# A change to a kernel

A Trainium2 kernel in Tile. Each change is traced through the code before it is run; then its result is given, and at the end why.

## The inputs

From the reference program:

~~~python
D_MODEL = 1024
BATCH = 1
SEQ = 512
DEPTH = 1
HEAD_DIM = 64
ROPE_DIM = HEAD_DIM // 4
ROPE_THETA = 500000.0
Q_BLOCK = 128
A_HEADS = 8
A_KV_RANK = 256
A_TOPK_MAX = 256
IDX_HEADS = 8
IDX_DIM = 32
IDX_ROPE = IDX_DIM // 4
B_PATTERNS = ((128, 1), (512, 4), (2048, 16))
B_HEADS_PER_GROUP = 4
B_HEADS = B_HEADS_PER_GROUP * len(B_PATTERNS)
N_EXPERTS = 64
TOP_K = 8
N_GROUPS = 8
TOPK_GROUPS = 4
D_EXPERT = 256
D_SHARED = 256
ROUTED_SCALE = 2.5
MOE_BLOCK = 128
ALPHA = (2.0 * DEPTH) ** 0.25
BETA = (8.0 * DEPTH) ** -0.25
LN_EPS = 1e-5
RMS_EPS = 1e-6
IN_SIZES = (A_HEADS * HEAD_DIM, A_KV_RANK, ROPE_DIM, IDX_HEADS * IDX_DIM, IDX_DIM, IDX_HEADS,
            B_HEADS * HEAD_DIM, B_HEADS * HEAD_DIM, B_HEADS * HEAD_DIM, D_MODEL, D_MODEL)
IN_TOTAL = sum(IN_SIZES)
V_COL_BLOCK = 8
kernel_name = 'hybrid_dsa_dilated_moe_deepnorm'
~~~

The reference program's inputs, by name, type and shape:

~~~text
x: float32 [1, 512, 1024]
positions: int32 [1, 512]
w_in: float32 [1, 1024, 5432]
b_gate: float32 [1, 2048]
g_kv: float32 [1, 256]
w_uk: float32 [1, 256, 8, 48]
w_uv: float32 [1, 256, 8, 64]
w_branch_a: float32 [1, 512, 1024]
w_branch_b: float32 [1, 256, 1024]
w_o: float32 [1, 1024, 1024]
ln1_g: float32 [1, 1024]
ln1_b: float32 [1, 1024]
w_router: float32 [1, 1024, 64]
router_bias: float32 [1, 64]
w1_e: float32 [1, 64, 1024, 256]
w3_e: float32 [1, 64, 1024, 256]
w2_e: float32 [1, 64, 256, 1024]
ws1: float32 [1, 1024, 256]
ws3: float32 [1, 1024, 256]
ws2: float32 [1, 256, 1024]
ln2_g: float32 [1, 1024]
ln2_b: float32 [1, 1024]
~~~

## The kernel

This version passes the check below. Parts that the changes do not touch are left out, as marked.

~~~python
import math
from contextlib import ExitStack
import numpy as np
import concourse.bass as bass
import concourse.tile as tile
from concourse import mybir
F32 = mybir.dt.float32
F32R = mybir.dt.float32r
BF16 = mybir.dt.bfloat16
I32 = mybir.dt.int32
AF = mybir.ActivationFunctionType
OP = mybir.AluOpType
AX = mybir.AxisListType
# ... lines 14 to 23 stand in the diff
REPL = -3.4e38
MAGIC = 12582912.0
TWO_PI = 6.283185307179586
PI_C1 = 6.28125
PI_C2 = float(np.float32(0.0019340515136718750))
PI_C3 = TWO_PI - PI_C1 - PI_C2
PI_LIM = 3.1415925
# ... lines 31 to 37 stand in the diff
NCST1 = _C["ident"][0]
def const_pack():
    c = np.zeros((128, NCST), np.float32)
    p = np.arange(128)[:, None]
    f = np.arange(128)[None, :]
    def put(k, v):
        c[:, _C[k][0]:_C[k][1]] = v
    put("ident", np.eye(128))
    put("cb", np.where(f <= p, 0.0, NEG))
    put("dn", np.concatenate([np.where(f >= p, 0.0, NEG), np.where(f <= p, 0.0, NEG)], 1))
    put("dp", np.concatenate([np.where(f <= p, 0.0, NEG),
                              np.where((f <= p) & ((p - f) % 4 == 0), 0.0, NEG)], 1))
    put("iota1", f + 1.0 + 0.0 * p)
    put("ut", (p <= f) * 1.0)
    g = np.arange(8)
    put("lt", (g[None, :] < g[:, None]).reshape(1, 64) * 1.0)
    e = np.arange(128) % 64
# ... lines 55 to 72 stand in the diff
    f = {k: np.asarray(v) for k, v in i.items()}
    def kp(w):
        k = w.shape[0] // 128
        return np.ascontiguousarray(w.reshape(k, 128, -1).transpose(1, 0, 2))
    x = f["x"][0]
    r = {}
    r["xT"] = kp(np.ascontiguousarray(x.T))
    r["xn"] = kp(x)
    pos = f["positions"][0]
    r["pos"] = np.ascontiguousarray(np.concatenate([pos.reshape(4, 128).T, pos.reshape(128, 4)], 1))
# ... lines 83 to 88 left out
    for j in range(4):
        blocks.append(np.concatenate([ga[:, 256 * j:256 * j + 256], gb[:, 256 * j:256 * j + 256]], 1))
# ... lines 91 to 115 left out
def hybrid_layer_kernel(tc, xT, xn, pos, w_idx, w_blk, w_uk, w_uv, w_ab, w_o, w_r, w_s13, w_s2, w_e, ln, b_gate,
# ... lines 117 to 119 left out
    V, A, T, G = nc.vector, nc.scalar, nc.tensor, nc.gpsimd
    mm = T.matmul
    cpool = es.enter_context(tc.tile_pool(name="cpool", bufs=1))
# ... lines 123 to 132 left out
    dpool = es.enter_context(tc.tile_pool(name="dpool", bufs=1, space=DRAM))
    def page(shape, dt=F32, name="pg"):
        return pages.tile([128] + shape, dt, name=name, tag="g")
    def page_x(shape, dt=F32, name="px"):
        return xtp.tile([128] + shape, dt, name=name, tag="x")
    def t4(shape, dt=F32, name="t4"):
        return w4.tile([128] + shape, dt, name=name, tag="a")
    def t2(shape, dt=F32, name="t2"):
        return w2.tile([128] + shape, dt, name=name, tag="a")
    def small(shape, name, dt=F32, bufs=2):
        return sm.tile([128] + shape, dt, name=name, tag=name, bufs=bufs)
    def pj(name="pj"):
        return ppj.tile([128, 512], F32, name=name, tag="pj")
    def ps_s(name="ps_s"):
        return pss.tile([128, 512], F32, name=name, tag="s")
# ... lines 148 to 153 left out
        for _ in a:
# ... lines 155 to 159 left out
        for _ in g:
# ... lines 161 to 167 left out
    def split_to(hi, lo, raw, eng=None):
        A.copy(hi, raw)
        (eng or V).tensor_tensor(lo, raw, hi, op=OP.subtract)
# ... lines 171 to 188 left out
    def C(k):
        a, b = _C[k]
        return c_t1[:, a:b] if b <= NCST1 else c_all[:, a - NCST1:b - NCST1]
    ident = C("ident")
# ... lines 193 to 195 left out
    ones_b = cpool.tile([128, 128], BF16, name="ones_b")
# ... lines 197 to 202 left out
        nc.sync.dma_start(rb, bass.AP(tensor=rbias.tensor, offset=rbias.offset, ap=[[0, 128], [1, NE]]))
# ... lines 204 to 206 left out
        V.tensor_copy(tok_b, C("tok").rearrange("p (c a) -> p c a", c=4))
        V.memset(ones_b, 1.0)
    def split(raw, n, name="sp", eng=None, own=False):
        a = raw.shape[1]
        sp = page([2, n], F32R, name=name) if own else spp.tile([128, 2, n], F32R, name=name, tag="sp")
        hi = sp[:, 0].rearrange("p (a b) -> p a b", a=a)
        lo = sp[:, 1].rearrange("p (a b) -> p a b", a=a)
        split_to(hi, lo, raw, eng)
        return hi, lo
    def stream(src, K, N, cut=(4, 4), xload=None):
        k = 0
        for n in cut:
# ... lines 219 to 222 left out
            for j in range(0, n, 2):
                m = min(2, n - j)
                hi, lo = split(raw[:, j:j + m], m * N, eng=sp_eng[0])
# ... lines 226 to 232 left out
    def mm3(o_, ah, al, bh, bl, start, stop):
        mm(o_, lhsT=ah, rhs=bh, start=start, stop=False)
        mm(o_, lhsT=ah, rhs=bl, start=False, stop=False)
        mm(o_, lhsT=al, rhs=bh, start=False, stop=stop)
# ... lines 237 to 293 left out
        V.tensor_tensor(ang, ang, kk, op=OP.add)
# ... lines 295 to 297 left out
    def rope(q, H, nf, cos, sin):
        x = q.rearrange("p h (a f) -> p h a f", a=2)
        sh = [128, H, 2, nf]
# ... lines 301 to 303 left out
        V.tensor_tensor(ta, x, cos.unsqueeze(1).unsqueeze(1).broadcast_to(sh), op=OP.mult)
        V.tensor_tensor(tb, x, sin.unsqueeze(1).unsqueeze(1).broadcast_to(sh), op=OP.mult)
        V.tensor_tensor(x[:, :, 0], ta[:, :, 0], tb[:, :, 1], op=OP.subtract)
        V.tensor_tensor(x[:, :, 1], ta[:, :, 1], tb[:, :, 0], op=OP.add)
    def rsqrt(v, n, name):
        i_ = small([n], name + "_i", I32)
        V.tensor_single_scalar(i_, v.bitcast(I32), 1, op=OP.arith_shift_right)
# ... lines 311 to 313 left out
        for it in range(3):
# ... lines 315 to 317 left out
            n_ = small([n], name + f"_n{it}")
# ... lines 319 to 321 left out
    def rsqrt1(v, name):
        i_ = small([1], name + "_i", I32)
        V.tensor_single_scalar(i_, v.bitcast(I32), 1, op=OP.arith_shift_right)
# ... lines 325 to 328 left out
        for it in range(3):
            q_ = small([1], name + f"_q{it}")
            V.scalar_tensor_tensor(q_, r_, vh, r_, op0=OP.mult, op1=OP.mult)
            n_ = small([1], name + f"_n{it}")
# ... lines 333 to 342 left out
    def idx_post():
        for c in range(4):
# ... lines 345 to 360 left out
            for h2 in range(2):
                pt = ps_t(F32R)
# ... lines 363 to 366 left out
            pt = ps_t(F32R)
# ... lines 368 to 372 left out
            pt = ps_t()
# ... lines 374 to 411 left out
        V.tensor_tensor_reduce(out=junk, in0=ckr[:, c], in1=ckr[:, c], scale=1.0, scalar=0.0, op0=OP.mult,
                               op1=OP.add, accum_out=ssq[:, c:c + 1])
    def ckv_norm():
# ... lines 415 to 418 left out
        for r in range(2):
            pt = ps_t()
# ... lines 421 to 425 left out
    def qk_done(dst, off):
        def f(c, ps):
# ... lines 428 to 431 left out
            pt = ps_t()
# ... lines 433 to 470 left out
    def gates(b, src, two=True, nxt=None):
        g_ = page([4, 512], name="gt")
        gt.append(g_)
        def prod(p_, kt, hi, lo, q):
            qs = slice(q * 128, (q + 1) * 128)
            mm3(p_, hi[:, qs], lo[:, qs], xh[kt // 4][:, kt % 4], xl[kt // 4][:, kt % 4], kt == 0, kt == 7)
        def done(q, p_):
            d = 2 * b + q % 2 + (8 if q >= 2 else 0)
            A.activation(g_[:, q], p_, AF.Tanh, scale=0.5, bias=bgh[:, d:d + 1])
# ... lines 480 to 482 left out
    def join(a, b, at):
        for n, _ in enumerate(a):
            yield
            if n >= at:
                next(b, None)
        yield from b
    def fill(s_aq):
        s_uk = Pre(uk_load())
        dst["aq"] = page([4, 512], name="aqT")
# ... lines 492 to 494 left out
        dst["bqk0"] = page([4, 512], name="bqk0")
        yield from proj_tok(s1, 512, x_nat, qk_done(dst["bqk0"], 0), nxt=s2_)
        dst["bq12"] = page([4, 512], name="bq12")
        yield from proj_tok(s2_, 512, x_perm, qk_done(dst["bq12"], 4), nxt=s3)
        dst["bk12"] = page([4, 512], name="bk12")
        s4 = wst(4)
        yield from proj_tok(s3, 512, x_perm, qk_done(dst["bk12"], 4), nxt=s4)
        bv12 = dst["bv12"] = page([4, 512], name="bv12")
        sg.append(wst(6))
        yield from proj_tok(s4, 512, x_perm, lambda c, ps: A.copy(bv12[:, c], ps), nxt=sg[0])
        flush()
    sg = []
    def softmax_rows(p_, n, bias, mx, den, name):
        L = t2([512], name=name)
        V.tensor_tensor_reduce(out=L[:, :n], in0=p_, in1=bias, scale=1.0, scalar=-3.4e38, op0=OP.add, op1=OP.max,
                               accum_out=mx)
        nm = small([1], "nm", bufs=4)
        V.tensor_scalar(nm, mx, -0.125, None, op0=OP.mult)
        A.activation(L[:, :n], L[:, :n], AF.Exp, scale=0.125, bias=nm, accum_out=den)
        return L
    def transpose_rows(L, n, name):
        pt = ps_t()
        for k in range(n // 128):
            T.transpose(pt[:, k * 128:(k + 1) * 128], L[:, k * 128:(k + 1) * 128], ident)
        PT = t2([512], name=name)
# ... lines 520 to 525 stand in the diff
        for c in range(4):
            n = 128 * (c + 1)
            po = ps_o()
            for j in range(4):
                PTs = []
                for hh in range(2):
                    pr = slice(64 * hh, 64 * hh + 64)
                    p_ = ps_s()
                    mm(p_[:, :n], lhsT=aqT[pr, j, c * 128:(c + 1) * 128], rhs=akT[pr, j, :n], start=True, stop=True)
                    mx = small([1], "mx", bufs=4)
                    den = small([1], "den", bufs=4)
                    L = softmax_rows(p_[:, :n], n, selb[c], mx, den, "L")
                    rd = small([1], "rd", bufs=4)
                    V.reciprocal(rd, den)
                    V.tensor_scalar(L[:, :n], L[:, :n], rd, None, op0=OP.mult)
                    PTs.append(transpose_rows(L, n, "PT"))
                    yield
                for k in range(c + 1):
                    for hh in range(2):
                        h = 2 * j + hh
                        mm(po[64 * hh:64 * hh + 64, j * 128:(j + 1) * 128], lhsT=av[:, k, h * 64:(h + 1) * 64],
                           rhs=PTs[hh][:, k * 128:(k + 1) * 128], start=(k == 0), stop=(k == c))
            pov = po.rearrange("p (j q) -> p j q", j=4)
            cc = slice(c * 128, (c + 1) * 128)
            split_to(aoT[0][:, :, cc], aoT[1][:, :, cc], pov)
    st0 = cpool.tile([128, 4, 2, 4], F32, name="st0")
    st1 = cpool.tile([128, 4, 2, 4], F32, name="st1")
    stn = cpool.tile([128, 4, 2, 4], F32, name="stn")
    boT = [None]
    def dilated_attn():
        od = page_x([2, 2, 512], name="od")
        bqk0, bq12, bk12 = dst["bqk0"], dst["bq12"], dst["bk12"]
        for grp in (0, 1):
            stt_ = (st0, st1)[grp]
            for c in range(4):
                po = ps_o()
                cc = slice(c * 128, (c + 1) * 128)
                for j in range(2):
                    PTs = []
                    for hh in range(2):
                        h = 2 * j + hh
                        pr = slice(64 * hh, 64 * hh + 64)
# ... lines 568 to 603 left out
        A.activation(wgt, wgt, AF.Exp, scale=0.125)
# ... lines 605 to 631 left out
    def ab_load(b):
        raw = page([6, 256], name="rab")
        nc.sync.dma_start(raw, w_ab[b])
        lo_ = t4([2, 512], F32R, name="spb")
# ... lines 636 to 639 left out
    def branches(b, src, nxt=None):
        g_ = gt[b]
        hl = next(iter(src))
        for d in range(2):
            ds_ = slice(d * 128, (d + 1) * 128)
            pa, pb = ps_s(), (ps_t() if d == 0 else ps_o())
# ... lines 646 to 662 left out
    def expert_load(q, eid=None, eng=()):
        src = w_e[q:q + 1] if eid is None else w_e[bass.ds(nc.sync.value_load(eid[0:1, bass.ds(q, 1)], min_val=0,
                                                                             max_val=NE - 1), 1)]
# ... lines 666 to 679 left out
    with tc.manual_schedule(engines={mybir.EngineType.SP}):
        drain(proj_tok(Pre(stream(w_idx, 8, 312, NX, xld)), 312, x_nat, idx_done, two=False, nxt=s_ckv, at=AT))
# ... lines 682 to 684 left out
    for _ in range(NF):
# ... lines 686 to 693 left out
    V.tensor_scalar(bgh, bgh, 0.5, None, op0=OP.mult)
    def fill2():
# ... lines 696 to 698 left out
        sg.append(wst(8))
        yield from gates(1, sg[1], nxt=sg[2])
    f2 = fill2()
    for _ in range(N0):
        next(f2)
    weave(dilated_attn(), 35, f2, ND)
    drain(f2)
    def fill3():
        sg.append(wst(9))
        yield from gates(2, sg[2], two=False, nxt=sg[3])
        yield from gates(3, sg[3], two=False)
    mh[:] = [page([8, 256], F32R, name=f"mh{i}") for i in range(2)]
    ml[:] = [page([8, 256], F32R, name=f"ml{i}") for i in range(2)]
# ... lines 712 to 720 left out
    def ln_bcast(i, name, eng=None):
        t_ = page([2, D], name=name)
        (eng or nc.scalar).dma_start(t_, bass.AP(tensor=ln.tensor, offset=ln.offset + 2 * i * D, ap=[[0, 128], [1, 2 * D]]))
        return t_
    def layer_norm(z, gb, o_, name):
        bs = small([2, 6], name + "_bs")
        for i in range(2):
            V.bn_stats(bs[:, i], z[:, i * 512:(i + 1) * 512])
        mv = small([2], name + "_mv")
        V.bn_aggr(mv, bs)
        ve = small([1], name + "_ve")
        V.tensor_scalar(ve, mv[:, 1:2], 1e-5, None, op0=OP.add)
        r_ = rsqrt1(ve, name)
        V.scalar_tensor_tensor(z, z, mv[:, 0:1], gb[:, 0], op0=OP.subtract, op1=OP.mult)
        V.scalar_tensor_tensor(o_, z, r_, gb[:, 1], op0=OP.mult, op1=OP.add)
    wts = {}
    ln1 = ln_bcast(0, "ln1")
    h_sb = [page_x([2, D], name=f"h{i}") for i in range(2)]
    hT = []
# ... lines 740 to 749 stand in the diff
    hz = [h_sb[1 - c // 2][:, c % 2] for c in range(4)]
    OST = (1,2,5,8)
    GA = 2
    FL = (8,2,1,5,0,2,1)
    wo_sp = []
    def wo_pieces():
        for half in range(2):
            for k in (0, 4):
                raw = page([4, 512], name="raw")
                nc.sync.dma_start(raw, w_o[half][:, k:k + 4])
                for j in (0, 2):
                    yield half, k + j, split(raw[:, j:j + 2], 1024, "wo", own=len(wo_sp) >= 5)
    def wo_tile(c):
        ct = slice(c % 2 * 128, c % 2 * 128 + 128)
        ps = [pj() for _ in range(2)]
        src = wo_pieces() if c == 0 else iter(wo_sp)
        for half, k, (hi, lo) in src:
            if c == 0:
                wo_sp.append((half, k, (hi, lo)))
            if k == 0:
                hs = slice(half * 512, (half + 1) * 512)
                xt_ = t2([512], name="xt_")
                nc.scalar.dma_start(xt_, xn[:, c, hs])
            for r in range(2):
                kd = k + r
                mm3(ps[half], mh[c // 2][:, kd, ct], ml[c // 2][:, kd, ct], hi[:, r], lo[:, r], kd == 0,
                    kd == 7)
            if k == 6:
                V.scalar_tensor_tensor(hz[c][:, hs], xt_, ALPHA, ps[half], op0=OP.mult, op1=OP.add)
            yield
    xsel = cpool.tile([128, 4, 4, NE], BF16, name="xsel")
    def route(c):
        cc = slice(c * 128, (c + 1) * 128)
        pl = ps_s()
        for kt in range(8):
            mm(pl[:, :NE], lhsT=hT[c // 2][:, c % 2, kt], rhs=wr_sb[:, kt], start=(kt == 0), stop=(kt == 7))
        yield
        rt = t2([4, NE], name="rt")
        s_, bi, wr_ = rt[:, 0], rt[:, 1], rt[:, 2]
        A.activation(s_, pl[:, :NE], AF.Tanh, scale=0.5)
        V.tensor_scalar(s_, s_, 0.5, 0.5, op0=OP.mult, op1=OP.add)
        V.tensor_tensor(bi, s_, rb, op=OP.add)
# ... lines 792 to 795 left out
        gs = small([8], "gs")
        V.tensor_tensor(gs, g8[:, :, 0], g8[:, :, 1], op=OP.add)
        top = small([8], "top")
        V.max(out=top, in_=gs)
        V.memset(top[:, 4:8], -REPL)
        rk = small([8], "rk")
        V.match_replace(out=rk, in_to_replace=top, in_values=gs, imm_value=REPL)
        V.tensor_scalar(rk, rk, -3.2e38, NEG, op0=OP.is_gt, op1=OP.mult)
        V.tensor_tensor(bg, bg, rk.unsqueeze(2).broadcast_to([128, 8, 8]), op=OP.add)
        e8 = small([8], "e8")
        V.max(out=e8, in_=bi)
        V.match_replace(out=bi, in_to_replace=e8, in_values=bi, imm_value=REPL)
# ... lines 808 to 810 left out
        ws = small([1], "ws")
        V.tensor_reduce(ws, s_, axis=AX.X, op=OP.add)
        V.reciprocal(ws, ws)
        V.tensor_scalar(s_, s_, ws, 2.5, op0=OP.mult, op1=OP.mult)
        V.tensor_copy(xsel[:, c, 1], s_)
        V.tensor_tensor(wr_, s_, xsel[:, c, 1], op=OP.subtract)
        V.tensor_copy(xsel[:, c, 2], wr_)
        V.tensor_tensor(wr_, wr_, xsel[:, c, 2], op=OP.subtract)
        V.tensor_copy(xsel[:, c, 3], wr_)
    def h_rows(c):
        layer_norm(hz[c], ln1, hz[c], "ln1")
        (nc.scalar if HQ else nc.sync).dma_start(hD[c * 128:(c + 1) * 128], hz[c])
        yield
        if c % 2 == 0:
            hT.append(page([2, 8, 128], name=f"hT{c // 2}"))
        for q in range(2):
            pt = ps_t() if q == 0 else ps_o()
            for k in range(4):
                kk_ = 4 * q + k
                T.transpose(pt[:, k * 128:(k + 1) * 128], hz[c][:, kk_ * 128:(kk_ + 1) * 128], ident)
            dst_ = hT[c // 2][:, c % 2, 4 * q:4 * q + 4].rearrange("p k t -> p (k t)")
            if q and c == 3 and HV:
                V.tensor_copy(dst_, pt)
            else:
                A.copy(dst_, pt)
        yield
        ro = route(c)
# ... lines 838 to 847 stand in the diff
        for c in range(4):
            for c2 in range(c + 1):
                mm(pp[:, c * n:(c + 1) * n], lhsT=(ut_b if c2 == c else ones_b), rhs=selx[:, c2], start=(c2 == 0),
# ... lines 851 to 860 stand in the diff
        if qs is None or tw_ is not None:
# ... lines 862 to 892 stand in the diff
        pc = ps_o()
        for c in range(4):
            mm(pc[:, 0:NE], lhsT=ones_b, rhs=xsel[:, c, 0], start=(c == 0), stop=(c == 3))
        for c in range(4):
            mm(pc[:, NE:NE + 2], lhsT=seld[:, c].rearrange("p a e -> p (a e)"), rhs=ones_b[:, 0:2], start=(c == 0),
               stop=(c == 3))
        cn = small([NE + 2], "cn", bufs=1)
        A.copy(cn, pc[:, 0:NE + 2])
        V.memset(cn[:, 0:N_STAT], -1.0)
        own = cn[:, NE:NE + 1]
        b1 = small([NE], "b1", bufs=1)
        V.scalar_tensor_tensor(b1, cn[:, 0:NE], own, C("lte"), op0=OP.is_equal, op1=OP.mult)
        V.scalar_tensor_tensor(b1, cn[:, 0:NE], own, b1, op0=OP.is_gt, op1=OP.add)
        rk = small([1], "rke", bufs=1)
        V.tensor_reduce(rk, b1, axis=AX.X, op=OP.add)
        sc = C("stat")
        V.tensor_scalar(rk, rk, sc[:, 0:1], sc[:, 1:2], op0=OP.mult, op1=OP.add)
        V.tensor_scalar(Pm, C("rq"), rk, None, op0=OP.is_equal)
        ecol = small([1], "ecol", BF16, bufs=1)
# ... lines 912 to 914 left out
        mm(pe[0:1, 0:NE], lhsT=ecol[0:NE], rhs=Pm[0:NE, 0:NE], start=True, stop=True)
        V.tensor_copy(eid, pe[0:1, 0:NE])
        pt = ps_t(BF16, 1024)
        for c in range(4):
            for a in range(2):
                T.transpose(pt[:, (2 * c + a) * 128:(2 * c + a + 1) * 128],
                            xsel[:, c, 2 * a:2 * a + 2].rearrange("p a e -> p (a e)"), identb)
        xT_ = t2([1024], BF16, name="xselT")
        A.copy(xT_, pt)
        yield
        for a in range(2):
            pq = pj()
            for c in range(4):
                mm(pq[:, c * 128:(c + 1) * 128], lhsT=xT_[:, (2 * c + a) * 128:(2 * c + a + 1) * 128], rhs=Pm,
                   start=True, stop=True)
            pv = pq.rearrange("p (c b e) -> p c b e", c=4, b=2)
            if a == 0:
                A.copy(selq, pv[:, :, 0])
                V.tensor_copy(tw[:, :, :, 0], pv[:, :, 1])
# ... lines 934 to 959 stand in the diff
    xgs, xts = {}, {}
    def gather_rows(ii, xg):
        G.indirect_dma_start(out=xg, out_offset=None, in_=hD[:, :],
                             in_offset=bass.IndirectOffsetOnAxis(ap=ii[:, 0:1], axis=0),
# ... lines 964 to 991 stand in the diff
        for n in range(2):
            if n and last:
# ... lines 994 to 1001 stand in the diff
        p_ = pj()
        for kt in range(8):
            mm(p_, lhsT=hT[c // 2][:, c % 2, kt], rhs=s13[kt // 4][:, kt % 4], start=(kt == 0), stop=(kt == 7))
            yield
        si = t2([256], name="si")
        A.activation(si, p_[:, :256], AF.Silu)
        V.tensor_tensor(si, si, p_[:, 256:], op=OP.mult)
        sh_si[c] = si
    def shared_out(c):
        pt = ps_o()
        for f in range(2):
            T.transpose(pt[:, f * 128:(f + 1) * 128], sh_si[c][:, f * 128:(f + 1) * 128], ident)
        at = t2([2, 128], name="ats")
        A.copy(at, pt[:, :256].rearrange("p (f t) -> p f t", f=2))
        yield
        y = t4([D], name="ys")
        for n in range(2):
            py = pj()
            for f in range(2):
# ... lines 1021 to 1027 stand in the diff
        yield from shared_out(0)
        yield from shared(2)
        yield from shared_out(1)
        yield from shared(3)
        yield from shared_out(2)
        yield
        yield from shared_out(3)
    sh_rest = shared_all()
# ... lines 1036 to 1044 stand in the diff
            wts[q] = expert_load(q, None if q < N_STAT else eid)
# ... lines 1046 to 1075 stand in the diff
        for c in range(4):
            for n, _ in enumerate(wo_tile(c)):
                if c and n in (0, 4, 5, 6):
                    next(ch[c - 1], None)
            if c:
                next(ch[c - 1], None)
            for j in WL[c]:
                wts[j] = expert_load(j)
            if c == 0:
                for i in range(2):
                    s13.append(page([4, 512], name=f"s13{i}"))
                    nc.sync.dma_start(s13[i], w_s13[:, 4 * i:4 * i + 4])
                s2.append(page([2, D], name="s2"))
                nc.sync.dma_start(s2[0], w_s2)
        for j in WL[4]:
            wts[j] = expert_load(j)
        xg2 = [page([2, D], name=f"xg{i}") for i in range(GA - 1)]
        for _ in range(PL):
            split_next(G)
        next(ch[3])
        drain(ch[2])
        for x_ in xg2:
            G.memset(x_, 0.0)
        for n in FL[:3]:
            fill_sh(n)
# ... lines 1101 to 1111 stand in the diff
            wts[2] = expert_load(2, None, EG)
# ... lines 1113 to 1126 stand in the diff
        fill_sh(FL[6])
# ... lines 1128 to 1139 stand in the diff
                lists[n - 2] += tile_list(ohs[n - 2], tiles[n - 2], tws)[1:]
# ... lines 1141 to 1215 stand in the diff
                        ph = ps_s()
                        for p_ in range(4):
                            hi, lo = split(w_[p_ // 2].rearrange("p (k n) -> p k n", k=4)[:, 2 * (p_ % 2):][:, :2], 1024)
# ... lines 1219 to 1225 stand in the diff
                            for n_ in range(2):
# ... lines 1227 to 1238 stand in the diff
        V.bn_aggr(mv[:, c], bs)
        V.scalar_tensor_tensor(zs[c], zs[c], mv[:, c, 0:1], ln2[0][:, 0], op0=OP.subtract, op1=OP.mult)
        ve = small([1], "ve2", bufs=4)
        V.tensor_scalar(ve, mv[:, c, 1:2], 1e-5, None, op0=OP.add)
        r_ = rsqrt1(ve, ("ln1", "ln2")[c % 2])
        if c in LG:
            A.activation(zs[c], zs[c], AF.Copy, scale=r_)
            G.tensor_tensor(zs[c], zs[c], ln2[0][:, 1], op=OP.add)
        else:
            V.scalar_tensor_tensor(zs[c], zs[c], r_, ln2[0][:, 1], op0=OP.mult, op1=OP.add)
        nc.sync.dma_start(out[c * 128:(c + 1) * 128], zs[c])
    es.close()
_ORDER = ["xT", "xn", "pos", "w_idx", "w_blk", "w_uk", "w_uv", "w_ab", "w_o", "w_r", "w_s13", "w_s2", "w_e", "ln",
          "b_gate", "g_kv", "rbias", "cst"]
def kernel(**inputs):
# ... lines 1254 to 1258 left out
    for name in _ORDER:
        a = np.ascontiguousarray(packed[name])
        arrays[f"in_{name}_dram"] = a
        args.append(nc.dram_tensor(f"in_{name}_dram", a.shape, mybir.dt.from_np(a.dtype), kind="ExternalInput").ap())
    args.append(nc.dram_tensor("out_0_dram", (S, D), F32, kind="ExternalOutput").ap())
# ... lines 1264 to 1266 left out
    return r.results[0]["out_0_dram"].reshape(1, S, D)
~~~

## The check

Each version is built for the chip and then run in the instruction-level simulator with its race detector on. The run must end, and the outputs must be finite and agree with the reference within bounds. A version can fail by a data race, a semaphore race, a deadlock, NaN or inf, wrong values, a read of memory that it has not written, or a refusal by the build. The simulator fills memory that was never written with NaN and refuses most reads of bytes that still belong to an earlier tile. Tile gives a tile its slot at its first write; tiles of one tag take their slots in the order in which the code first writes them, while other ready work may be reordered; a deadlock over slots is found when the kernel is built.

## Change 1, to the kernel above

~~~diff
--- before.py
+++ after.py
@@ -14,10 +14,21 @@
 PSUM = bass.MemoryType.PSUM
 DRAM = bass.MemoryType.DRAM
 S, D = 512, 1024
+EMPTY = 2048.0
 NE = 64
 N_STAT = 4
-N_SOLO = 2
-N_TILE = N_STAT + N_SOLO + (NE - N_STAT - N_SOLO) // 2
+N_SOLO = 22
+N_PAIR = (NE - N_STAT - N_SOLO) // 2
+def tile_plan():
+    tiles, q, s = [[i] for i in range(N_STAT)], N_STAT, 0
+    for m in range(N_PAIR):
+        tiles.append([q, q + 1])
+        q += 2
+        while s * N_PAIR < (m + 1) * N_SOLO:
+            tiles.append([q])
+            q, s = q + 1, s + 1
+    return tiles
+TILES = tile_plan()
 ALPHA = 2.0 ** 0.25
 NEG = -1.0e30
 FILL = -3.0e38
@@ -31,7 +42,7 @@
 _C = {}
 _n = 0
 for _k, _w in (("cb", 128), ("dn", 256), ("dp", 256), ("ut", 128), ("inv", 8), ("tok", 8),
-               ("ident", 128), ("iota1", 128), ("lt", 64), ("lte", 64), ("rq", 128), ("stat", 3)):
+               ("ident", 128), ("iota1", 128), ("lt", 64), ("lte", 64), ("rq", 128), ("stat", 3), ("cap", 64), ("half", 1)):
     _C[_k] = (_n, _n + _w)
     _n += _w
 NCST = _n
@@ -55,18 +66,21 @@
     put("lte", (np.arange(64)[None, :] < e[:, None]) * 1.0)
     rq = np.zeros(64)
     rq[:N_STAT] = 1000 + np.arange(N_STAT)
-    rq[N_STAT:N_STAT + N_SOLO] = np.arange(N_SOLO)
-    npair = (64 - N_STAT - N_SOLO) // 2
-    m = np.arange(npair)
-    rq[N_STAT + N_SOLO::2] = N_SOLO + m
-    rq[N_STAT + N_SOLO + 1::2] = N_SOLO + 2 * npair - 1 - m
+    solo = [t[0] for t in TILES[N_STAT:] if len(t) == 1]
+    rq[solo] = np.arange(N_SOLO)
+    for m, t in enumerate([t for t in TILES if len(t) == 2]):
+        rq[t] = N_SOLO + m, N_SOLO + 2 * N_PAIR - 1 - m
+    cap = np.full(64, 64.0)
+    cap[solo + list(range(N_STAT))] = 128.0
+    put("cap", cap[None])
+    put("half", np.where(p >= 64, 512.0, 0.0))
     put("rq", np.where((np.arange(128) // 64)[None, :] == (np.arange(128) // 64)[:, None], np.tile(rq, 2)[None], -7.0))
     put("stat", np.stack([np.where(e >= N_STAT, 1.0, 0.0), np.where(e < N_STAT, 1000.0 + e, 0.0), e * 1.0], 1))
     inv = np.float32(500000.0) ** (-np.arange(0, 16, 2, dtype=np.float32) / np.float32(16))
     put("inv", inv.astype(np.float32)[None])
     tok = np.zeros((128, 4, 2), np.float32)
     tok[:, :, 0] = p
-    tok[:, :, 1] = 128.0 * np.arange(4)[None] - 512.0
+    tok[:, :, 1] = 128.0 * np.arange(4)[None] - EMPTY
     put("tok", tok.reshape(128, 8))
     return c
 def pack_inputs(i):
@@ -520,6 +534,7 @@
         A.copy(PT[:, :n], pt[:, :n])
         return PT
     aoT = [None, None]
+    HALF = [slice(0, 64), slice(64, 128)]
     def sparse_attn():
         aoT[:] = [page([4, 512], F32R, name=f"aoT{i}") for i in range(2)]
         aqT = dst["aq"]
@@ -740,10 +755,10 @@
     s13, s2 = [], []
     wr_sb = t2([8, NE], name="wr_sb")
     nc.scalar.dma_start(wr_sb, w_r)
-    pos1 = cpool.tile([128, 4, N_TILE], F32, name="pos1")
+    pos1 = cpool.tile([128, 4, NE], F32, name="pos1")
     pos0 = cpool.tile([128, 4, N_STAT], F32, name="pos0")
     hD = dpool.tile([S, D], F32, name="hD")
-    accD = dpool.tile([S, D], F32, name="accD")
+    accD = dpool.tile([2 * S, D], F32, name="accD")
     HQ = 1
     HV = 1
     YG = 0
@@ -838,10 +853,11 @@
         yield next(ro)
         ya = t4([D], name="ya")
         if YG:
-            G.tensor_scalar(ya, hz[c], ALPHA, None, op0=OP.mult)
+            G.tensor_scalar(ya, hz[c], 0.5 * ALPHA, None, op0=OP.mult)
         else:
-            A.activation(ya, hz[c], AF.Copy, scale=ALPHA)
-        nc.scalar.dma_start(accD[c * 128:(c + 1) * 128], ya)
+            A.activation(ya, hz[c], AF.Copy, scale=0.5 * ALPHA)
+        for a_ in (0, S):
+            nc.scalar.dma_start(accD[a_ + c * 128:a_ + (c + 1) * 128], ya)
         yield from ro
     def places(dst_, selx, n):
         pp = ps_o()
@@ -851,10 +867,13 @@
                    stop=(c2 == c))
         V.tensor_tensor(dst_, pp[:, :4 * n].rearrange("p (c e) -> p c e", c=4), selx, op=OP.mult)
     tws = cpool.tile([128, 4, N_STAT, 3], BF16, name="tws")
-    def one_hot(pos_, i):
+    def one_hot(pos_, qs):
         oh = t2([4, 128], BF16, name="oh")
-        V.tensor_tensor(oh, C("iota1").unsqueeze(1).broadcast_to([128, 4, 128]),
-                        pos_[:, :, i].unsqueeze(2).broadcast_to([128, 4, 128]), op=OP.is_equal)
+        m = len(qs)
+        sh = [128, 4, m, 128 // m]
+        V.tensor_tensor(oh.rearrange("p c (m s) -> p c m s", m=m),
+                        C("iota1")[:, :128 // m].unsqueeze(1).unsqueeze(1).broadcast_to(sh),
+                        pos_[:, :, qs[0]:qs[0] + m].unsqueeze(3).broadcast_to(sh), op=OP.is_equal)
         return oh
     def slot_mm(oh, qs, tw_):
         pl = ps_o()
@@ -862,31 +881,35 @@
             for c in range(4):
                 mm(pl[:, 0:2], lhsT=oh[:, c], rhs=tok_b[:, c], start=(c == 0), stop=(c == 3))
         if tw_ is not None:
+            w_ = 128 // len(qs)
             for c in range(4):
-                mm(pl[:, 2:2 + 3 * len(qs)], lhsT=oh[:, c],
-                   rhs=tw_[:, c, qs[0]:qs[0] + len(qs)].rearrange("p q a -> p (q a)"), start=(c == 0), stop=(c == 3))
+                for m, q in enumerate(qs):
+                    ms = slice(m * w_, (m + 1) * w_)
+                    mm(pl[ms, 2:5], lhsT=oh[:, c, ms], rhs=tw_[:, c, q], start=(c == 0), stop=(c == 3))
         return pl
-    def slot_rows(pl):
+    def slot_rows(pl, pair=False):
         lo_ = small([1], "li", bufs=4)
-        V.tensor_scalar(lo_, pl[:, 1:2], 512.0, None, op0=OP.add)
+        V.tensor_scalar(lo_, pl[:, 1:2], EMPTY, None, op0=OP.add)
         ii = small([1], "ii", I32, bufs=8)
         V.tensor_tensor(ii, pl[:, 0:1], lo_, op=OP.add)
-        return ii
-    def slot_weights(pl, n):
-        wv = small([2], "wv", bufs=8)
-        V.tensor_reduce(wv[:, :n], pl[:, 2:2 + 3 * n].rearrange("p (q a) -> p q a", a=3), axis=AX.X, op=OP.add)
+        if not pair:
+            return ii, ii
+        jj = small([1], "jj", I32, bufs=6)
+        V.scalar_tensor_tensor(jj, lo_, C("half"), pl[:, 0:1], op0=OP.add, op1=OP.add)
+        return ii, jj
+    def slot_weights(pl):
+        wv = small([1], "wv", bufs=8)
+        V.tensor_reduce(wv, pl[:, 2:5], axis=AX.X, op=OP.add)
         return wv
     def tile_list(oh, qs, tw_):
         pl = slot_mm(oh, qs, tw_)
-        return [slot_rows(pl), slot_weights(pl, len(qs))]
-    tiles = [[q] for q in range(N_STAT + N_SOLO)]
-    tiles += [[q, q + 1] for q in range(N_STAT + N_SOLO, NE, 2)]
+        return [slot_rows(pl, len(qs) == 2), slot_weights(pl)]
+    tiles = TILES
     lists = {}
     Pm = cpool.tile([128, 128], BF16, name="Pm")
     eid = cpool.tile([1, NE], I32, name="eid")
     tw = cpool.tile([128, 4, NE, 3], BF16, name="tw")
     selq = cpool.tile([128, 4, NE], BF16, name="selq")
-    selt = cpool.tile([128, 4, N_TILE], BF16, name="selt")
     def order():
         seld = t2([4, 2, NE], BF16, name="seld")
         V.tensor_copy(seld, xsel[:, :, 0].unsqueeze(2).broadcast_to([128, 4, 2, NE]))
@@ -934,26 +957,21 @@
             else:
                 V.tensor_copy(tw[:, :, :, 1], pv[:, :, 0])
                 A.copy(tw[:, :, :, 2], pv[:, :, 1])
-        q0 = N_STAT + N_SOLO
-        V.tensor_copy(selt[:, :, :q0], selq[:, :, :q0])
-        V.tensor_tensor(selt[:, :, q0:], selq[:, :, q0::2], selq[:, :, q0 + 1::2], op=OP.max)
         yield
-        places(pos1, selt, N_TILE)
+        places(pos1, selq, NE)
         yield
     nbi = cpool.tile([1, NE + 1], I32, name="nbi")
     def spill():
-        q0 = N_STAT + N_SOLO
         pc = ps_o()
         for c in range(4):
-            mm(pc[0:1, 0:N_TILE], lhsT=ones_b[:, 0:1], rhs=selt[:, c], start=(c == 0), stop=(c == 3))
-        nt = t2([3, N_TILE], name="nt")[0:1]
-        for b in range(3):
-            V.tensor_scalar(nt[:, b], pc[0:1, 0:N_TILE], 128.5 + 128.0 * b, None, op0=OP.is_gt)
+            mm(pc[0:1, 0:NE], lhsT=ones_b[:, 0:1], rhs=selq[:, c], start=(c == 0), stop=(c == 3))
+        nt = t2([6, NE], name="nt")[0:1]
+        V.tensor_tensor(nt[:, 5], pc[0:1, 0:NE], C("cap")[0:1], op=OP.subtract)
+        for b in range(4):
+            V.tensor_scalar(nt[:, b], nt[:, 5], 0.5 + 128.0 * b, None, op0=OP.is_gt)
+        V.tensor_tensor(nt[:, 0:2], nt[:, 0:2], nt[:, 2:4], op=OP.add)
         V.tensor_tensor(nt[:, 0], nt[:, 0], nt[:, 1], op=OP.add)
-        V.tensor_tensor(nt[:, 0], nt[:, 0], nt[:, 2], op=OP.add)
-        V.tensor_copy(nbi[:, 0:q0], nt[:, 0, 0:q0])
-        V.tensor_copy(nbi[:, q0:NE:2], nt[:, 0, q0:])
-        V.tensor_copy(nbi[:, q0 + 1:NE:2], nt[:, 0, q0:])
+        V.tensor_copy(nbi[:, 0:NE], nt[:, 0])
         nm_ = t2([1], name="nmx")[0:1]
         V.tensor_reduce(nm_, nt[:, 0], axis=AX.X, op=OP.max)
         V.tensor_copy(nbi[:, NE:NE + 1], nm_)
@@ -964,28 +982,38 @@
                              bounds_check=S - 1, oob_is_err=False)
         return xg
     def gather(i):
-        xgs[i] = gather_rows(lists[i][0], xg2[i // 2 % (GA - 1)][:, i % 2])
-    def xpose_to(xt, xg, q):
+        xgs[i] = gather_rows(lists[i][0][0], xg2[i // 2 % (GA - 1)][:, i % 2])
+    def xpose_to(xt, xg, q, parts=True):
         pt = ps_t()
         for k in range(4):
             kk_ = 4 * q + k
             T.transpose(pt[:, k * 128:(k + 1) * 128], xg[:, kk_ * 128:(kk_ + 1) * 128], ident)
-        split_to(xt[:, 0, 4 * q:4 * q + 4], xt[:, 1, 4 * q:4 * q + 4], pt.rearrange("p (k t) -> p k t", k=4))
+        pv = pt.rearrange("p (k t) -> p k t", k=4)
+        if parts:
+            split_to(xt[:, 0, 4 * q:4 * q + 4], xt[:, 1, 4 * q:4 * q + 4], pv)
+        else:
+            A.copy(xt[:, 4 * q:4 * q + 4], pv)
     def xpose(i, q):
+        parts = len(tiles[i]) == 1
         if q == 0:
-            xts[i] = page_x([2, 8, 128], F32R, name="xt")
-        xpose_to(xts[i], xgs[i], q)
+            xts[i] = page_x([2, 8, 128], F32R, name="xt") if parts else page_x([8, 128], name="xtn")
+        xpose_to(xts[i], xgs[i], q, parts)
     def act_si(ph, w_):
         si = t2([256], name="si")
         A.activation(si, ph[:, 0:256], AF.Silu)
         V.scalar_tensor_tensor(si, si, w_, ph[:, 256:512], op0=OP.mult, op1=OP.mult)
         return si
-    def act_t(si):
+    def act_t(si, parts=True):
         pt = ps_o()
         for f in range(2):
             T.transpose(pt[:, f * 128:(f + 1) * 128], si[:, f * 128:(f + 1) * 128], ident)
+        pv = pt[:, :256].rearrange("p (f t) -> p f t", f=2)
+        if not parts:
+            at = t2([2, 128], name="atn")
+            A.copy(at, pv)
+            return at
         at = t2([2, 2, 128], F32R, name="at")
-        split_to(at[:, 0], at[:, 1], pt[:, :256].rearrange("p (f t) -> p f t", f=2))
+        split_to(at[:, 0], at[:, 1], pv)
         return at
     def finish(ii, py, last=False):
         y = t4([D], name="y")
@@ -994,8 +1022,8 @@
                 V.tensor_copy(y[:, n * 512:(n + 1) * 512], py[n])
             else:
                 A.copy(y[:, n * 512:(n + 1) * 512], py[n])
-        G.indirect_dma_start(out=accD[:, :], out_offset=bass.IndirectOffsetOnAxis(ap=ii[:, 0:1], axis=0),
-                             in_=y, in_offset=None, compute_op=OP.add, bounds_check=S - 1, oob_is_err=False)
+        G.indirect_dma_start(out=accD[:, :], out_offset=bass.IndirectOffsetOnAxis(ap=ii[1][:, 0:1], axis=0),
+                             in_=y, in_offset=None, compute_op=OP.add, bounds_check=2 * S - 1, oob_is_err=False)
     sh_si = {}
     def shared(c):
         cc = slice(c * 128, (c + 1) * 128)
@@ -1021,7 +1049,7 @@
                 mm(py, lhsT=at[:, f], rhs=s2[0][:, f, n * 512:(n + 1) * 512], start=(f == 0), stop=(f == 1))
                 yield
             A.copy(y[:, n * 512:(n + 1) * 512], py)
-        G.dma_start(accD[c * 128:(c + 1) * 128], y, accum_op=OP.add)
+        G.dma_start(accD[S + c * 128:S + (c + 1) * 128], y, accum_op=OP.add)
     def shared_all():
         yield from shared(0)
         yield from shared(1)
@@ -1036,9 +1064,8 @@
     def fill_sh(n):
         for _ in range(n):
             next(sh_rest, None)
-    LOOK = 2
+    HOLD = 5
     SHE = 2
-    OHP = 1
     AHEAD = 4
     def prefetch(q):
         if q < NE and q not in wts:
@@ -1046,30 +1073,24 @@
     WL = ((),(0,),(),(1,),())
     EG = (0,1,2)
     PL = 5
-    tile_of = {q: i for i, tl in enumerate(tiles) for q in tl}
+    NTL = len(tiles)
     steps = []
-    TE = 0
-    for q in range(NE + 1):
-        if q == NE - 1 and TE:
-            steps += [(q - 1, 4), (q - 1, 5)] + [(q, p_) for p_ in range(4)]
-            continue
+    for i in range(NTL + 1):
         for p_ in range(4):
-            if q < NE:
-                steps.append((q, p_))
-            if q > 0 and p_ in (2, 3):
-                steps.append((q - 1, 2 + p_))
+            if i < NTL:
+                steps.append((i, p_))
+            if i > 0 and p_ in (2, 3):
+                steps.append((i - 1, 2 + p_))
+    cut = [(tiles[i][0], p_) for i, p_ in steps if len(tiles[i]) == 1]
+    cut.reverse()
     pieces, lpend = {}, []
-    todo = iter(steps)
     def split_next(eng=None):
-        st_ = next(todo, None)
-        if st_ is None:
-            return
-        q, p_ = st_
-        if p_ == 0 and eng is None:
-            for j in range(q + AHEAD + 1):
-                prefetch(j)
+        if not cut or cut[-1][0] not in wts:
+            return False
+        q, p_ = st_ = cut.pop()
         wp = wts[q][p_ // 2].rearrange("p (k n) -> p k n", k=4)
         pieces[st_] = split(wp[:, 2 * (p_ % 2):2 * (p_ % 2) + 2], 1024, eng=eng)
+        return True
     A.activation(small([1], "warm", bufs=1), ident[:, 0:1], AF.Silu)
     with tc.manual_schedule(engines={mybir.EngineType.PE, mybir.EngineType.SP, mybir.EngineType.Pool}):
         ch = [h_rows(c) for c in range(4)]
@@ -1101,11 +1122,11 @@
             next(ch[3])
         fill_sh(FL[3])
         places(pos0, xsel[:, :, 0, 0:N_STAT], N_STAT)
-        ohs = [one_hot(pos0, 0)]
+        ohs = [one_hot(pos0, [0])]
         fill_sh(FL[4])
         for i in range(2):
             if i:
-                ohs.append(one_hot(pos0, 1))
+                ohs.append(one_hot(pos0, [1]))
             lists[i] = [slot_rows(slot_mm(ohs[i], None, None))]
             gather(i)
         if 2 not in wts:
@@ -1113,14 +1134,14 @@
         drain(ch[3])
         for j in range(3):
             V.tensor_copy(tws[:, :, :, j], xsel[:, :, 1 + j, 0:N_STAT])
-        ohs.append(one_hot(pos0, 2))
+        ohs.append(one_hot(pos0, [2]))
         fill_sh(FL[5])
         lists[2] = tile_list(ohs[2], tiles[2], tws)
         xpose(0, 0)
         fill_sh(1)
         xpose(0, 1)
         gather(2)
-        ohs.append(one_hot(pos0, 3))
+        ohs.append(one_hot(pos0, [3]))
         od_ = order()
         next(od_)
         lists[3] = tile_list(ohs[3], tiles[3], tws)
@@ -1128,12 +1149,13 @@
     for q in range(AHEAD):
         prefetch(q)
     LG = (1,)
-    dummies, ln2 = [], []
+    ln2 = []
     phs, sis, ats, pys = {}, {}, {}, {}
+    lq = [tl[-1] for tl in tiles]
     with tc.manual_schedule():
-        for n, (q, p_) in enumerate(steps):
-            i = tile_of[q]
-            first, last = q == tiles[i][0], q == tiles[i][-1]
+        for n, (i, p_) in enumerate(steps):
+            qs = tiles[i]
+            pair = len(qs) == 2
             if n in OST:
                 next(od_, None)
             if n in (2, 3):
@@ -1141,75 +1163,78 @@
             if lpend and p_ == 3:
                 j, oh = lpend.pop()
                 lists[j] = tile_list(oh, tiles[j], tw)
-            if p_ == 0 and first and n and i + GA < len(tiles):
+            if p_ == 0 and n and i + GA < NTL:
                 gather(i + GA)
             j = i + GA + 1
-            if first and p_ == 1 + OHP and N_STAT <= j < len(tiles):
-                lpend.append((j, one_hot(pos1, j)))
+            if p_ == 2 and N_STAT <= j < NTL:
+                lpend.append((j, one_hot(pos1, tiles[j])))
             if n == max(OST) + 1:
                 spill()
             if i and n % SHE == 0 and next(sh_rest, 1) == 1 and not ln2:
                 ln2.append(ln_bcast(1, "ln2", nc.sync))
-                for i_ in range(5):
-                    dummies.append(page([2048], name=f"dum{i_}"))
-                    nc.sync.dma_start(dummies[-1][:, :8], pos.bitcast(F32))
-            if p_ == 4 and q == NE - 2 and TE:
-                sis[q] = act_si(phs.pop(q), lists[i][1][:, q - tiles[i][0]:][:, 0:1])
-                ats[q] = act_t(sis.pop(q))
-            if p_ == 0 and q > 0 and q - 1 in phs:
-                sis[q - 1] = act_si(phs.pop(q - 1), lists[tile_of[q - 1]][1][:, q - 1 - tiles[tile_of[q - 1]][0]:][:, 0:1])
-            while len(pieces) <= LOOK and len(pieces) < len(steps) - n:
-                split_next()
-            hi, lo = pieces.pop((q, p_))
+            if p_ == 0 and i > 0 and i - 1 in phs:
+                sis[i - 1] = act_si(phs.pop(i - 1), lists[i - 1][1])
+            if p_ == 0 and i or n == OST[1]:
+                for j in range(lq[i] + AHEAD + 1):
+                    prefetch(j)
+            while len(pieces) < HOLD:
+                if not split_next():
+                    break
+            if not pair:
+                hi, lo = pieces.pop((qs[0], p_))
             if p_ < 4:
                 if p_ == 0:
-                    phs[q] = ps_s()
+                    phs[i] = ps_s()
                 for r in range(2):
                     k = 2 * p_ + r
-                    mm3(phs[q], xts[i][:, 0, k], xts[i][:, 1, k], hi[:, r], lo[:, r], k == 0, k == 7)
+                    if pair:
+                        for q, rs_ in zip(qs, HALF):
+                            w1_ = wts[q][k // 4].rearrange("p (k n) -> p k n", k=4)
+                            mm(phs[i][rs_], lhsT=xts[i][:, k, rs_], rhs=w1_[:, k % 4], start=(k == 0), stop=(k == 7))
+                    else:
+                        mm3(phs[i], xts[i][:, 0, k], xts[i][:, 1, k], hi[:, r], lo[:, r], k == 0, k == 7)
             else:
                 f = p_ - 4
-                if first and f == 0:
+                if f == 0:
                     pys[i] = [pj(), pj()]
                 for n_ in range(2):
-                    mm3(pys[i][n_], ats[q][:, 0, f], ats[q][:, 1, f], hi[:, n_], lo[:, n_], first and f == 0,
-                        last and f == 1)
-                if last and f == 1:
+                    if pair:
+                        for m, rs_ in enumerate(HALF):
+                            w2_ = wts[qs[m]][2].rearrange("p (f n) -> p f n", f=2)
+                            mm(pys[i][n_][rs_], lhsT=ats[i][:, f, rs_], rhs=w2_[:, f, n_ * 512:(n_ + 1) * 512],
+                               start=(f == 0), stop=(f == 1))
+                    else:
+                        mm3(pys[i][n_], ats[i][:, 0, f], ats[i][:, 1, f], hi[:, n_], lo[:, n_], f == 0, f == 1)
+                if f == 1:
                     finish(lists[i][0], pys.pop(i), n == len(steps) - 1)
-            if p_ == 1 and q - 1 in sis:
-                ats[q - 1] = act_t(sis.pop(q - 1))
-            if p_ == 1 and last and i + 1 < len(tiles):
+            if p_ == 1 and i - 1 in sis:
+                ats[i - 1] = act_t(sis.pop(i - 1), len(tiles[i - 1]) == 1)
+            if p_ == 1 and i + 1 < NTL:
                 xpose(i + 1, 0)
-            if p_ == 4 and q + 2 < NE and q + 1 == tiles[tile_of[q + 1]][-1]:
-                xpose(tile_of[q + 1] + 1, 1)
-            if q == 0 and p_ == 2:
+            if p_ == 4 and i + 2 < NTL:
+                xpose(i + 2, 1)
+            if n == 2:
                 xpose(1, 1)
-            if q == NE - 1 and p_ == 3:
-                sis[q] = act_si(phs.pop(q), lists[i][1][:, q - tiles[i][0]:][:, 0:1])
-                ats[q] = act_t(sis.pop(q))
-            if n == len(steps) - 4:
-                for d_ in dummies:
-                    G.memset(d_[:, :8], 0.0)
+            if i == NTL - 1 and p_ == 3:
+                sis[i] = act_si(phs.pop(i), lists[i][1])
+                ats[i] = act_t(sis.pop(i), not pair)
     def overflow():
-        q0 = N_STAT + N_SOLO
-        with tc.If(nc.values_load(nbi[0:1, NE:NE + 1], min_val=0, max_val=3) > 0):
+        with tc.If(nc.values_load(nbi[0:1, NE:NE + 1], min_val=0, max_val=4) > 0):
             posq = t2([4, NE], name="posq")
-            V.tensor_copy(posq[:, :, :q0], pos1[:, :, :q0])
-            V.tensor_copy(posq[:, :, q0::2], pos1[:, :, q0:])
-            V.tensor_copy(posq[:, :, q0 + 1::2], pos1[:, :, q0:])
+            V.tensor_tensor(posq, pos1, C("cap").unsqueeze(1).broadcast_to([128, 4, NE]), op=OP.subtract)
             with tc.For_i(0, NE, 1) as q:
-                with tc.If(nc.values_load(nbi[0:1, bass.ds(q, 1)], min_val=0, max_val=3) > 0):
+                with tc.If(nc.values_load(nbi[0:1, bass.ds(q, 1)], min_val=0, max_val=4) > 0):
                     w_ = expert_load(q, eid)
                     pc, wc = t2([4, 1], name="pc"), t2([4, 1, 3], BF16, name="wc")
                     V.tensor_copy(pc, posq[:, :, bass.ds(q, 1)])
                     V.tensor_copy(wc, tw[:, :, bass.ds(q, 1)])
-                    for b in range(1, 4):
+                    for b in range(4):
                         pb = t2([4, 1], name="pb")
                         V.tensor_scalar(pb, pc, -128.0 * b, None, op0=OP.add)
-                        ii, wv = tile_list(one_hot(pb, 0), [0], wc)
+                        ii, wv = tile_list(one_hot(pb, [0]), [0], wc)
                         xg = page([D], name="xgo")
                         G.memset(xg, 0.0)
-                        gather_rows(ii, xg)
+                        gather_rows(ii[0], xg)
                         xt = page_x([2, 8, 128], F32R, name="xt")
                         xpose_to(xt, xg, 0)
                         xpose_to(xt, xg, 1)
@@ -1219,7 +1244,7 @@
                             for r in range(2):
                                 k = 2 * p_ + r
                                 mm3(ph, xt[:, 0, k], xt[:, 1, k], hi[:, r], lo[:, r], k == 0, k == 7)
-                        at = act_t(act_si(ph, wv[:, 0:1]))
+                        at = act_t(act_si(ph, wv))
                         py = [pj(), pj()]
                         for f in range(2):
                             hi, lo = split(w_[2].rearrange("p (k n) -> p k n", k=4)[:, 2 * f:2 * f + 2], 1024)
@@ -1227,12 +1252,14 @@
                                 mm3(py[n_], at[:, 0, f], at[:, 1, f], hi[:, n_], lo[:, n_], f == 0, f == 1)
                         finish(ii, py)
     overflow()
-    zs = [page([D], name="z") for _ in range(4)]
+    zs = [page([2, D], name="z") for _ in range(4)]
     mv = small([4, 2], "mv2", bufs=1)
+    for a_ in (1, 0):
+        for c in range(4):
+            nc.sync.dma_start(zs[c][:, a_], accD[a_ * S + c * 128:a_ * S + (c + 1) * 128])
     for c in range(4):
-        nc.sync.dma_start(zs[c], accD[c * 128:(c + 1) * 128])
-    rs = []
-    for c in range(4):
+        V.tensor_tensor(zs[c][:, 0], zs[c][:, 0], zs[c][:, 1], op=OP.add)
+        zs[c] = zs[c][:, 0]
         bs = small([2, 6], "bs2", bufs=4)
         for i in range(2):
             V.bn_stats(bs[:, i], zs[c][:, i * 512:(i + 1) * 512])
~~~

### Trace

**1. Hunks in order.**
- Constants: `EMPTY`, `N_SOLO = 22`, `tile_plan()`, `TILES`, plus new columns `cap` (64) and `half` (1). `rq` is rebuilt and `tok` is offset by `EMPTY`.
- `HALF` slices. `pos1` grows to NE columns and `accD` to 1024 rows.
- `h_rows` writes `0.5*ALPHA*h` into both halves of `accD`.
- `one_hot`, `slot_mm`, `slot_rows`, `slot_weights`, `tile_list` handle two experts of 64 slots. New small tag `jj`; `selt` is removed.
- `order`/`spill`: `pos1` comes from `selq`, and there are four overflow levels.
- `xpose`, `act_t`: a plain F32 variant for pairs. `finish` scatters by `ii[1]`. Shared output goes to rows 512 and up.
- `steps` run over tiles; `cut` holds only single-expert pieces; `HOLD = 5`; prefetch moves.
- Main loop: pair matmuls into partition halves. The dummies are gone.
- `overflow`: `b` runs 0 to 3. The tail adds two `accD` halves.

**2. Plan and ranks.** N_PAIR = (64-4-22)/2 = 19. For m=0, 0<22 and 19<22 add two solos, then 38<22 fails: [4,5],[6],[7]. m=1: 38<44 adds one, then 57<44 fails: [8,9],[10]. m=18 ends when s*19 reaches 418, so s=22. Experts: 4+38+22 = 64; NTL = 45. Every pair is followed by at least one solo. Ranks: solos 0..21, pairs 22+m and 59-m, covering 22..59 once. Static experts have `cn = -1`, so the others occupy ranks 0..59. The permutation is complete.

**3. Constants.** Are the offsets exact in BF16? `tok[:, :, 1]` holds -2048, -1920, -1792, -1664, which are -16, -15, -14, -13 times 128: exact. A filled slot gives p+128c; an empty one gives 2048. `cap` and `half` follow `ident`, so `C()` takes them from `c_all`, the tile that also serves `iota1` and `stat`. Its load is left out; the input's width comes from `NCST`, which includes them.

**4. Pair slots.** `one_hot` compares `iota1[:, :64]` with `pos1[:, :, q:q+2]` in shape [128,4,2,64]: three free dims, as `rope` already uses. Half m, slot s matches the token of rank s+1 of expert q+m; unselected tokens have 0 and never match. `slot_mm` first completes `pl[:, 0:2]`, then interleaves `pl[0:64, 2:5]` and `pl[64:128, 2:5]`. Does one start destroy the other's sum? On the Trainium skill's PSUM page a start clears bits only in the bank × written quadrants, never data. The halves own quadrants 0-1 and 2-3, and the first group is finished. All of 2:5 is written before `tensor_reduce` reads it. No loss.

**5. Scatter indices.** `scalar_tensor_tensor(jj, lo_, C("half"), pl[:, 0:1], ...)` has one PSUM tensor input, so it is legal for VectorE. Lower-half rows become 512..1023; empties become 2048 or 2560, above `2 * S - 1`. A token chosen by both experts of a pair therefore names rows t and 512+t, not one row twice. The DMA page warns that repeated rows within one accumulating scatter lose an addend; the doubled `accD` prevents that. Gather uses `ii` with 2048 > 511 skipped. `xg2` was zeroed, so skipped rows stay finite.

**6. Lifetimes of lists.** Tile j's list is made at tile j-3, p=3, and finished at step (j,5), inside tile j+1. At most five are live: `ii` has 8 slots, `wv` 8, `jj` 6. The two duplicate lists at n=2,3 add only short entries. `lists[i] = [slot_rows(...)]` now holds a tuple; `gather` takes `[0][0]` and `finish` takes `ii[1]`, which is consistent.

**7. Step loop, first trips.** n=0..3 are (0,0)..(0,3); then (1,0),(1,1),(1,2),(0,4),(1,3),(0,5). PL=5 produces (0,0)..(0,3),(1,0), and experts 0 and 1 are loaded by `WL`. Prefetch at n=2 asks for expert 4 through `eid`. Is `eid` written? `order` is advanced before the loop, at n=1, and at the top of n=2. Any yield inside omitted lines 912-914 cannot be counted; with none or one, `eid` is written by n=1. `places(pos1, selq, NE)` then runs by n=5, before the one-hot for tile 4 at n=6 and `spill` at n=9. The question closes under that count.

**8. Pieces and slots.** Does holding five exceed the `sp` pool? `own=len(wo_sp) >= 5` leaves five `sp` tiles live through `wo_tile(1..3)`, so at least five exist. A sixth split waits only for a piece popped in an earlier step, whose matmuls precede it in program order. If the current step is single, its piece is either held or at the end of `cut` with its weights prefetched at that tile's p=0. `pieces.pop` finds it.

**9. Weight pages.** The pool size is left out. Counted in code order, the passing code at a split of (q,0) still had to use one w2 page of q-1 and 15 for q..q+4, plus `ln2`, `xg2` and five dummies: 23 pages. New at tile 4: experts 4..9 are 18 pages, minus page 0 of expert 6, because (6,0) and (6,1) are already split: 17. Add `hT1`, two `s13`, `s2`, `xg2`: 22. `hT0` was last read by `shared(1)`, done within the first 16 of 20 early advances. Later, 17 + 2 = 19. A solo after a pair needs fewer. A slot cycle is not likely.

**10. Pair matmuls.** `lhsT=xts[i][:, k, rs_]` is [128,64], rhs [128,512], output `phs[i][rs_]` in one bank. Page `k // 4`, block `k % 4` equals the single path's 2p+r. `w2_[:, f, n_*512:...]` equals `split` block 2f+n_. F32 operands of 512 columns and outputs at partition 64 already occur in `sparse_attn`. Interleaved halves use separate quadrants, as in step 4. The dtype of `expert_load` pages is left out.

**11. Rotation and end.** xpose(i,1) is done at (i-2,4), before gather(i+2) reuses its `xg2` half. `xts[i]` is last read at (i,3), before xpose(i+2,0) at (i+1,1): two live. `pys` lives only (i,4) to (i,5). End: (44,3) makes `ats[44]`, then (43,5),(44,4),(44,5); the final `finish` has n = 269.

**12. Overflow.** Pairs hold 64 slots, so counts above 64 must be handled. `posq = pos1 - cap` gives 1.. for the excess, 0 or less otherwise. b=0..3 covers 512-64 = 448. `nt` counts excess above 0.5, 128.5, 256.5, 384.5; adding rows 2:4 to 0:2 and then row 1 gives at most 4, matching `max_val=4`. Nothing is dropped or doubled.

**13. Tail and space.** Each half starts at 0.5·ALPHA·h, so the sum restores ALPHA·h; shared rows go only to the upper half. The loads follow all accumulations, and Tile orders them through `accD`. `z` is 8 KiB, the page size of `ln2`. `rs` has no use in the tail. Growth: `pos1` +464, constants +260, `jj` about +192, `selt` -280, about 640 bytes; the total cannot be formed.

**14. Forecast.** No fault was followed to a failure. The riskiest access is the pair's accumulating scatter, closed by `C("half")` with the 1024-row `accD`; next is page pressure, made unlikely by the count in step 9. The forecast is a pass, with remaining doubt on the unseen pool sizes and SBUF room.

Verdict before the run: it passes the check (chance of passing: 82 in 100).

### Result

The version passed the check. It also gave the right result on a Trainium2 chip.

## Why change 1 passed

A near version read memory that it had not written, or went out of bounds:

~~~text
RuntimeError: Attempt to read data for sbuf tensor eid_3746 (id: 605) accessed memory that's uninitialized
~~~

From that version to this one:

~~~diff
--- before.py
+++ after.py
@@ -1083,12 +1083,10 @@
                 steps.append((i - 1, 2 + p_))
     cut = [(tiles[i][0], p_) for i, p_ in steps if len(tiles[i]) == 1]
+    cut.reverse()
     pieces, lpend = {}, []
-    todo = iter(cut)
     def split_next(eng=None):
-        st_ = next(todo, None)
-        if st_ is None:
+        if not cut or cut[-1][0] not in wts:
             return False
-        q, p_ = st_
-        prefetch(q)
+        q, p_ = st_ = cut.pop()
         wp = wts[q][p_ // 2].rearrange("p (k n) -> p k n", k=4)
         pieces[st_] = split(wp[:, 2 * (p_ % 2):2 * (p_ % 2) + 2], 1024, eng=eng)
@@ -1177,5 +1175,5 @@
             if p_ == 0 and i > 0 and i - 1 in phs:
                 sis[i - 1] = act_si(phs.pop(i - 1), lists[i - 1][1])
-            if p_ == 0:
+            if p_ == 0 and i or n == OST[1]:
                 for j in range(lq[i] + AHEAD + 1):
                     prefetch(j)
~~~

The place most easily broken is the first prefetch through `eid`. In the loop, `for j in range(lq[i] + AHEAD + 1)` with tile 0 gives `lq[0] + AHEAD + 1 = 5`, so it reaches expert 4. `N_STAT` is 4, so `expert_load(q, None if q < N_STAT else eid)` reads `eid` with `nc.sync.value_load`. The bytes come from `V.tensor_copy(eid, pe[0:1, 0:NE])` inside `order()`, which advances once before the loop and then only at n in `OST = (1,2,5,8)`.

The near version has `if p_ == 0:`, true at n=0, after a single advance. Its message, an uninitialised read of `eid`, fits that line. It also shows that the left-out part of `order` before the write contains a yield, since otherwise the one early advance would have written `eid`.

This version has `if p_ == 0 and i or n == OST[1]:`. Tile 0's prefetch waits for n=2, and `next(od_, None)` stands earlier in the same trip, so `order` has been advanced three times. The next prefetch is at n=4. The deciding rule, that an unwritten read is refused, is the check's and the message's.

Pairs stay correct because lower-half rows go to the second 512 rows of `accD`.

The trace in hindsight. Step 7 decided it: it asked "Is `eid` written?" at n=2 and placed the third advance at the top of that trip. It did not try n=0, where the near version fails, and step 14 ranked the scatter and the page count as the riskiest instead. Step 7 rested on the left-out yields before the write. The near run shows at least one; two would put `places` at n=8, after the one-hot of tile 4 at n=6, so the pass implies exactly one. Steps 3, 9, 10 and 13 leaned on left-out loads, pool sizes and dtypes; the pass and the separate chip result settle those doubts for this version.

To carry over. When a prefetch is moved to a new trigger in a loop, work out its furthest index on the very first trip, and check that the generator step writing the index table has already been advanced by then.
